# A change to a kernel

A Trainium2 kernel in Tile. Each change is traced through the code before it is run; then its result is given, and at the end why.

## The inputs

From the reference program:

~~~python
D_MODEL = 1024
BATCH = 1
SEQ = 1024
DEPTH = 1
DEC_BATCH = 1
DEC_SEQ = 64
PAST_LEN = 2048
CHUNK = 64
PLE_DIM = 256
SB_WIDTH = D_MODEL // 2
SB_HEAD_DIM = 64
SB_HEADS = SB_WIDTH // SB_HEAD_DIM
SB_BLOCK = 128
SSM_WIDTH = D_MODEL // 2
SSM_GROUP = 16
SSM_GROUPS = SSM_WIDTH // SSM_GROUP
SSM_STATE = 64
D_FF = -(-8 * D_MODEL // (3 * 256)) * 256
IN_WIDTH = 3 * SB_WIDTH + SSM_WIDTH + 2 * D_MODEL
RMS_EPS = 1e-6
kernel_name = 'stickbreak_s5_streaming_step'
~~~

The reference program's inputs, by name, type and shape:

~~~text
x_prompt: float32 [1, 1024, 1024]
x_sample: float32 [1, 64, 1024]
cache_k: float32 [1, 1, 2048, 8, 64]
cache_v: float32 [1, 1, 2048, 8, 64]
state_ssm_re: float32 [1, 1, 32, 64]
state_ssm_im: float32 [1, 1, 32, 64]
p_prompt: float32 [1, 1, 1024, 256]
p_sample: float32 [1, 1, 64, 256]
norm_mix_pre: float32 [1, 1024]
norm_mix_post: float32 [1, 1024]
w_in: float32 [1, 1024, 4096]
ssm_a_re: float32 [1, 32, 64]
ssm_a_im: float32 [1, 32, 64]
ssm_log_dt: float32 [1, 32]
ssm_b_re: float32 [1, 32, 64, 16]
ssm_b_im: float32 [1, 32, 64, 16]
ssm_c_re: float32 [1, 32, 16, 64]
ssm_c_im: float32 [1, 32, 16, 64]
ssm_d: float32 [1, 512]
w_glu: float32 [1, 512, 512]
w_branch_attn: float32 [1, 512, 1024]
w_branch_ssm: float32 [1, 512, 1024]
w_out: float32 [1, 1024, 1024]
norm_ffn_pre: float32 [1, 1024]
norm_ffn_post: float32 [1, 1024]
w_ffn_gate: float32 [1, 1024, 2816]
w_ffn_up: float32 [1, 1024, 2816]
w_ffn_down: float32 [1, 2816, 1024]
norm_ple_pre: float32 [1, 1024]
norm_ple_post: float32 [1, 1024]
w_ple_gate: float32 [1, 1024, 1024]
w_ple_proj: float32 [1, 256, 1024]
~~~

## The kernel

This version passes the check below. Parts that the changes do not touch are left out, as marked.

~~~python
import math
from contextlib import ExitStack
import concourse.bass as bass
import concourse.tile as tile
from concourse import mybir
from concourse.masks import make_identity
F32 = mybir.dt.float32
F32R = mybir.dt.float32r
BF = mybir.dt.bfloat16
AF = mybir.ActivationFunctionType
OP = mybir.AluOpType
PSUM = bass.MemoryType.PSUM
DRAM = bass.MemoryType.DRAM
D = 1024
SEQ = 1024
DEC = 64
TOK = SEQ + DEC
# ... lines 18 to 23 left out
NCH = SEQ // T + 1 + DEC // T
S0 = SEQ // T + 1
CH = ((0, 364), (364, 362), (726, 362))
# ... lines 27 to 35 left out
EH, ED, EK, EW, EO = 'gv', 'g', 'a', 'a', 'a'
DAV = "av"
PD = 2
MAL = dict(pj=("pj", "pj", "z", "z", "z", "av"))
GAL = dict(pj=("pj", "pj", "tr", "tr"))
SAL = dict(pj=("pj", "pj", "av"), tr=("tr", "tr", "z"))
PAL = dict(pj=("z", "z", "z", "pj", "pj"))
XB, ZB = ("pj", "pj", "av", "z"), ("z", "z", "tr", "tr")
WAL = dict(wx=("pj",), wy=("z",), wz=("tr",), wd=("z", "av"))
WO = 6
WL = 2
def order(L, steps, d0, d1, p0, p1, gs, e):
# ... lines 48 to 55 left out
    ev.append((e, 4, "E"))
    return "".join(x[2] for x in sorted(ev))
ORDER = order(L=1.7, steps=(0, 0.23, 0.42, 0.76), d0=-0.09, d1=1.77, p0=-0.36, p1=1.49, gs=(9, 15, 3, 21), e=7)
class Net:
    def __init__(self, ctx, tc, I, O, dbg=None, upto=99):
        self.tc, self.nc, self.I, self.O, self.dbg, self.upto = tc, tc.nc, I, O, dbg or {}, upto
        self.ctx, self.Wx, self.nw, self.cut = ctx, None, 0, 0
    def consts(self):
        nc, tc = self.nc, self.tc
        K = self.K = self.ctx.enter_context(tc.tile_pool(name="K", bufs=1))
        self.dram = self.ctx.enter_context(tc.tile_pool(name="scratch", bufs=1, space=DRAM))
# ... lines 67 to 72 left out
        nc.gpsimd.affine_select(out=self.neg, in_=self.neg, compare_op=OP.is_gt, fill=-1e30,
# ... lines 74 to 76 left out
        for h in range(2):
            nc.gpsimd.affine_select(out=self.negd[h * 64:(h + 1) * 64], in_=self.negd[h * 64:(h + 1) * 64],
                                    compare_op=OP.is_gt, fill=-1e30, base=0, pattern=[[-1, DEC]],
# ... lines 80 to 86 left out
        self.H = K.tile([128, 8, 2, TOK], F32R, name="H")
    def unit(self, src, a, b, hi=None, lo=None, tag="w"):
        nc, W = self.nc, self.W
        raw = W.tile([128, a, b], F32, name="raw", tag=tag + "raw", bufs=self.wb[tag][0])
# ... lines 91 to 103 left out
    def hi_pool(self, out, in_):
        self.nc.gpsimd.tensor_scalar(out, in_, 1.0, 0.0, op0=OP.mult, op1=OP.add)
# ... lines 106 to 119 left out
    def rstd(self, pool, a, b=None):
        nc = self.nc
        y = pool.tile([128, 1], F32, name="rs", tag="rs", bufs=3)[:a.shape[0]]
        self.last_dve = nc.vector.scalar_tensor_tensor(y, a, EPS, self.zero[:a.shape[0]] if b is None else b, op0=OP.add, op1=OP.add)
        self.last_pool = nc.gpsimd.tensor_tensor(y, y, self.mhalf[:a.shape[0]], op=OP.pow)
# ... lines 125 to 131 left out
    def embed_in(self, P):
# ... lines 133 to 136 left out
        raw = [P.tile([128, D], F32, name=f"ur{k}") for k in range(2)]
# ... lines 138 to 142 left out
        pt = P.tile([128, 2, 2, SEQ], F32R, name="pt")
        pts = P.tile([128, 2, 2 * DEC], F32R, name="pts")
        U = []
        for k in range(2):
# ... lines 147 to 149 left out
            U.append(u)
        self.qd = self.dram.tile([TOK, D], F32, name="qd")
# ... lines 152 to 163 left out
        def product(t):
            q = P.tile([128, D], F32, name="q", tag="q", bufs=2)
            for n in range(2):
                s = slice(n * 512, (n + 1) * 512)
                ps = self.ps.tile([128, 512], F32, name="pj", tag="pj")
                if t < 8:
                    c = slice(t * 128, (t + 1) * 128)
                    self.mm3(ps, [(pt[:, k, 0, c], pt[:, k, 1, c], U[k][:, 0, s], U[k][:, 1, s]) for k in range(2)])
                    (nc.scalar.copy if n else nc.vector.tensor_copy)(q[:, s], ps)
# ... lines 173 to 178 left out
    def norm_in(self, P, PE, first):
# ... lines 180 to 184 left out
        for t in range(9):
# ... lines 186 to 199 left out
            nc.vector.scalar_tensor_tensor(xn[:r], x[:r], s, g[:r], op0=OP.mult, op1=OP.mult)
# ... lines 201 to 211 left out
    def hk(self, k, c0=0, n=TOK):
# ... lines 213 to 218 left out
    def fm_iter(self, w, n0, kt, evac, acts=None, chunks=CH, unit=None):
        wh, wl = unit or self.fm_unit(w, n0, kt)
        for ci, (c0, n) in enumerate(chunks):
            ps = self.ps.tile([128, 512], F32, name="pj", tag="pj")[:, :n]
            yield from self.mm3_iter(ps, [(wh[:, k], wl[:, k]) + (self.hk(k, c0, n) if acts is None else
# ... lines 224 to 227 left out
    def cmul(self, eng, dst, x, xs, lr, li, tmp, add=None):
        eng.tensor_tensor(tmp[0], x, lr, op=OP.mult)
        eng.tensor_tensor(tmp[1], xs, li, op=OP.mult)
        if add is None:
            eng.tensor_tensor(dst, tmp[0], tmp[1], op=OP.add)
        else:
            eng.tensor_tensor(tmp[0], tmp[0], tmp[1], op=OP.add)
            eng.tensor_tensor(dst, dst, tmp[0], op=OP.add)
    def ssm_load(self, S):
        nc, I = self.nc, self.I
# ... lines 238 to 242 left out
        braw = S.tile([128, 2, 16, 16], F32, name="braw")
        cn = S.tile([128, 2, 2, 2, 64], F32, name="cn")
        for h in range(2):
            nc.sync.dma_start(ldt[h * 64:(h + 1) * 64],
                              I["ssm_log_dt"][0:1, h * 16:(h + 1) * 16].to_broadcast([64, 16]))
            for r, n in enumerate(("ssm_b_re", "ssm_b_im")):
                nc.sync.dma_start(braw[h * 64:(h + 1) * 64, r],
# ... lines 250 to 254 left out
        self.raw = small, ldt, braw, cn, dT
    def ssm_tables(self, P, S):
        nc, I = self.nc, self.I
        V, A, G = nc.vector, nc.scalar, nc.gpsimd
        small, ldt, braw, cn, dT = self.raw
        ps = self.ps.tile([128, 512], F32, name="z", tag="z")
# ... lines 261 to 267 left out
        are, aim = ar[:, 0], ar[:, 1]
        ps = self.ps.tile([128, 512], F32, name="z", tag="z")
# ... lines 270 to 276 left out
        V.tensor_scalar(dc[:, 1], pv[:, 1], -1.0, None, op0=OP.mult)
# ... lines 278 to 291 left out
        for r, off in ((0, 0.25), (1, 0.0)):
            n = t16()
            V.tensor_scalar(n, ang, 1 / (2 * math.pi), off, op0=OP.mult, op1=OP.add)
            V.tensor_scalar(n, n, MAG, None, op0=OP.add)
            V.tensor_scalar(n, n, MAG, None, op0=OP.subtract)
            w = t16()
            V.scalar_tensor_tensor(w, n, -C1, ang, op0=OP.mult, op1=OP.add)
            V.scalar_tensor_tensor(w, n, -C2, w, op0=OP.mult, op1=OP.add)
            V.scalar_tensor_tensor(w, n, -C3, w, op0=OP.mult, op1=OP.add)
            if r == 0:
                V.tensor_scalar(w, w, math.pi / 2, None, op0=OP.add)
            V.tensor_scalar(w, w, 3.1415925, -3.1415925, op0=OP.min, op1=OP.max)
# ... lines 304 to 311 left out
        V.tensor_scalar(nr, lam[:, 0], 1.0, None, op0=OP.subtract)
# ... lines 313 to 319 left out
        def pair(l, conj=False):
            li = t16(2)
            V.tensor_scalar(li[:, 0], l[:, 1], 1.0 if conj else -1.0, None, op0=OP.mult)
            V.tensor_scalar(li[:, 1], l[:, 1], -1.0 if conj else 1.0, None, op0=OP.mult)
# ... lines 324 to 330 left out
        self.cmul(V, wt[:, :, :, 0], braw, braw[:, ::-1], *bc(fp, 16), tm)
# ... lines 332 to 337 left out
        for i in range(3 + LVL):
# ... lines 339 to 342 left out
            if i >= 2:
                li = P.tile([128, 2, 16], F32, name=f"sqi{i}")
                V.tensor_scalar(li[:, 0], sq[:, 1], -1.0, None, op0=OP.mult)
                V.tensor_copy(li[:, 1], sq[:, 1])
                self.lpow.append((sq[:, 0], li))
# ... lines 348 to 357 left out
    def ssm_response(self, P, S):
# ... lines 359 to 383 left out
        ps = self.ps.tile([128, 512], F32, name="z", tag="z")
        for g4 in range(4):
            nc.tensor.transpose(ps[:, g4 * 128:(g4 + 1) * 128], kt[:, g4 * 128:(g4 + 1) * 128], self.ident)
        ks = S.tile([128, 2, 16, 16], F32, name="ks", tag="tm1")
        V.tensor_copy(ks, ps.rearrange("p (g h c) -> p h g c", g=16, h=2))
        dd = S.tile([16, 32, 16], F32, name="dd", tag="tm0")
        V.tensor_tensor(dd, self.ident[:16, None, :16].to_broadcast([16, 32, 16]),
                        dT[:, :, None].to_broadcast([16, 32, 16]), op=OP.mult)
        ks0 = ks[0:16].rearrange("p h g c -> p (h g) c")
        V.tensor_add(ks0, ks0, dd)
        kd = self.kd = self.dram.tile([16, 32, T, 16], F32, name="kd")
        kv = kd.rearrange("c g n d -> n c g d")
        for n in range(T):
            nc.gpsimd.dma_start(kv[n], ks[n * 16:(n + 1) * 16].rearrange("p h g c -> p (h g) c"))
# ... lines 398 to 403 left out
    def u_proj(self, P):
        nc = self.nc
        self.udr = self.dram.tile([512, T, NCH], F32, name="udr")
        self.ut = P.tile([128, 32, NCH], F32, name="ut")
        src = self.udr.rearrange("(m g c) t n -> m t c g n", m=4, c=16)
        for m in (0, 2, 1, 3):
            us = P.tile([128, T, NCH], F32, name="us", tag="us", bufs=2)
            nc.vector.memset(us[:, :, S0 - 1:S0], 0.0)
            def evac(ci, c0, n, ps, us=us):
                a = c0 // T
                b = min(c0 + n, SEQ) // T
                nc.scalar.activation(us[:, :, a:b].rearrange("p t c -> p c t"),
                                     ps[:, :(b - a) * T].rearrange("p (c t) -> p c t", t=T), AF.Copy)
                if c0 + n > SEQ:
                    nc.scalar.activation(us[:, :, S0:].rearrange("p t c -> p c t"),
                                         ps[:, SEQ - c0:].rearrange("p (c t) -> p c t", t=T), AF.Copy)
            self.fm_cols(self.I["w_in"][0], 3 * SBW + m * 128, 8, evac, chunks=CHU)
# ... lines 421 to 440 left out
    def ssm_scan(self, Q):
# ... lines 442 to 445 left out
        def step(dst, x, n, lv):
# ... lines 447 to 452 left out
            self.cmul(V, dst, x, x[:, ::-1], lr[:, None, :, None].to_broadcast([128, 2, 16, n]),
                      li[:, :, :, None].to_broadcast([128, 2, 16, n]), tt, add=True)
        def cols(a, s, n):
            return hist[:, :, :, a:a + (n - 1) * s + 1:s]
        for b, N in ((0, SEQ // T), (S0, DEC // T)):
# ... lines 458 to 476 left out
    def ssm_out(self, Q, U):
        nc = self.nc
        V, hist = nc.vector, self.hist
        ps = self.ps.tile([128, 512], F32, name="tr", tag="tr")
# ... lines 481 to 492 left out
        self.ydr = self.dram.tile([512, T, NCH], F32, name="ydr")
# ... lines 494 to 506 left out
    def glu(self, P):
        nc = self.nc
        Y, YA, B = [], [], []
        for k in range(4):
            y = P.tile([128, T, NCH], F32, name="y", tag="y", bufs=4)
            nc.sync.dma_start(y, self.ydr[k * 128:(k + 1) * 128])
            ya = P.tile([128, 2, TOK], F32R, name="ya", tag="ya", bufs=4)
            for c0, n0, n in ((0, 0, SEQ // T), (SEQ, S0, DEC // T)):
                h, l = (ya[:, i, c0:c0 + n * T].rearrange("p (c t) -> p t c", t=T) for i in range(2))
                self.split(h, l, y[:, :, n0:n0 + n])
            Y.append(y)
            YA.append(ya)
        for m in range(4):
            s = P.tile([128, TOK], F32, name="sg", tag="sg", bufs=2)
# ... lines 521 to 523 left out
            for c0, n0, n in ((0, 0, SEQ // T), (SEQ, S0, DEC // T)):
# ... lines 525 to 528 left out
            b = P.tile([128, 2, TOK], F32R, name="bs", tag="bs", bufs=4)
            self.split(b[:, 0], b[:, 1], s)
            B.append(b)
        for m in range(8):
            g = P.tile([128, TOK], F32, name="gl", tag="gl", bufs=2)
# ... lines 534 to 536 left out
            self.fm_cols(self.I["w_branch_ssm"][0], m * 128, 4, evac, acts=B)
            nc.sync.dma_start(self.gd[8 + m], g)
    def project_pair(self, PB, PA, j, out):
        nc, P = self.nc, PA
        PJ = PB if j % 2 else PA
        w_in = self.I["w_in"][0]
        qh = P.tile([128, SEQ], F32R, "qh", "hl")
        ql = P.tile([128, SEQ], F32R, "ql", "hl")
        qb = PJ.tile([128, 128], F32, "qb", f"qb{j % 2}")
        nc.gpsimd.memset(qb, 0.0)
        def evac_q(ci, c0, n, ps):
            m = min(n, SEQ - c0)
            nc.scalar.activation(qh[:, c0:c0 + m], ps[:, :m], AF.Copy, scale=0.125)
            nc.vector.scalar_tensor_tensor(ql[:, c0:c0 + m], ps[:, :m], 0.125, qh[:, c0:c0 + m],
                                           op0=OP.mult, op1=OP.subtract)
# ... lines 552 to 555 left out
        if j:
            yield from self.fm_iter(w_in, j * 128, 8, evac_q)
        else:
            x = self.projected(PB.tile([128, 2, SEQ], F32R, "ks", "ks").bitcast(F32).rearrange("p a b -> p (a b)")[:, :TOK], 0)
            for ci, (c0, n) in enumerate(CH):
                evac_q(ci, c0, n, x[:, c0:c0 + n])
        Q = [PJ.tile([128, SEQ], F32R, "qs", f"qs{j % 2}") for h in range(2)]
        for h in range(2):
            for i in range(2):
                nc.sync.dma_start(Q[h][i * 64:(i + 1) * 64].bitcast(F32),
                                  (qh, ql)[i][h * 64:(h + 1) * 64].bitcast(F32))
        kt = P.tile([128, TOK], F32, "kT", "raw")
        if not j:
            self.projected(kt, 1)
        kn = PJ.tile([128, DEC], F32, "kn", f"kn{j % 2}")
        kh = P.tile([128, SEQ], F32R, "kh", "hl")
        kl = P.tile([128, SEQ], F32R, "kl", "hl")
        def evac_k(ci, c0, n, ps):
            m = min(n, SEQ - c0)
            nc.scalar.activation(kh[:, c0:c0 + m], ps[:, :m], AF.Copy)
            if j:
                nc.scalar.activation(kt[:, c0:c0 + n], ps, AF.Copy)
            nc.vector.tensor_sub(kl[:, c0:c0 + m], ps[:, :m], kh[:, c0:c0 + m])
            if m < n:
                nc.vector.tensor_copy(kn, ps[:, m:n])
        if j:
            yield from self.fm_iter(w_in, SBW + j * 128, 8, evac_k)
        else:
            for ci, (c0, n) in enumerate(CH):
                evac_k(ci, c0, n, kt[:, c0:c0 + n])
        self.tok_out(P, kt, 2, 6, j, None)
        K = []
        for h in range(2):
            ks = PB.tile([128, 2, SEQ], F32R, "ks", "ks")
            for i in range(2):
                for r in range(2):
                    nc.sync.dma_start(ks[i * 64:(i + 1) * 64, r].bitcast(F32),
                                      (kh, kl)[r][h * 64:(h + 1) * 64].bitcast(F32))
            K.append(ks)
        vt = P.tile([128, TOK], F32, "vT", "raw")
        def evac_v(ci, c0, n, ps):
            nc.scalar.activation(vt[:, c0:c0 + n], ps, AF.Copy)
        if j:
            yield from self.fm_iter(w_in, 2 * SBW + j * 128, 8, evac_v)
        else:
            self.projected(vt, 2)
        V = [PJ.tile([128, 8, 2, HD], F32R, "vs", f"vs{j % 2}") for _ in range(2)]
        vn = PJ.tile([DEC, 128], F32, "vn", f"vn{j % 2}")
        self.tok_out(P, vt, 3, 7, j, (V, vn))
        out[j] = list(zip(Q, K, V)), (kn, qb, vn)
    def projected(self, x, i):
        self.nc.sync.dma_start(x, self.pp[i])
        return x
    def tok_out(self, P, xt, op, os_, j, v):
        nc = self.nc
        for half in range(2):
            ps = self.ps.tile([128, 512], F32, name="tr", tag="tr")
            for i in range(4):
                c = half * 512 + i * 128
                nc.tensor.transpose(ps[:, i * 128:(i + 1) * 128], xt[:, c:c + 128], self.ident)
            ob = P.tile([128, 4, 128], F32, "ob", "ob")
            nc.vector.tensor_copy(ob, ps.rearrange("p (t d) -> p t d", t=4))
            dst = self.O[op][0, 0].rearrange("(t p) h d -> p t (h d)", p=128)
            nc.sync.dma_start(dst[:, half * 4:half * 4 + 4, j * 128:(j + 1) * 128], ob)
            if v:
                for h in range(2):
                    o = v[0][h][:, half * 4:half * 4 + 4]
                    x = ob[:, :, h * 64:(h + 1) * 64]
                    self.hi_pool(o[:, :, 0], x)
                    nc.gpsimd.tensor_sub(o[:, :, 1], x, o[:, :, 0])
        ps = self.ps.tile([128, 512], F32, name="tr", tag="tr")
        nc.tensor.transpose(ps[:DEC, :128], xt[:, SEQ:], self.ident)
        ob = v[1] if v else P.tile([128, 4, 128], F32, "ob", "ob")[:DEC, 0]
        nc.vector.tensor_copy(ob, ps[:DEC, :128])
        nc.sync.dma_start(self.O[os_][0, 0].rearrange("t h d -> t (h d)")[:, j * 128:(j + 1) * 128], ob)
    def copy(self, e, out, in_):
        if e == 'a':
            self.nc.scalar.activation(out, in_, AF.Copy)
        else:
            self.nc.vector.tensor_copy(out, in_)
# ... lines 636 to 653 stand in the diff
            nb = 2 * (i2 + 1)
            av = None
            parts = []
            carry = [None, None]
            m = (0, 0, 2, 4)[i2]
            for b0, b1 in ((m, nb), (0, m)) if m else ((0, nb),):
                ws = []
                for i in range(2):
                    qi = 2 * i2 + i
                    e1 = min(b1, qi + 1)
                    c0, n = b0 * 128, (e1 - b0) * 128
                    z = self.ps.tile([128, 512], F32, name="z", tag="z")[:, :n]
                    q = qs[:, qi * 128:(qi + 1) * 128]
                    last = b1 == nb
                    for r in range(2):
                        mile = nc.tensor.matmul(z, q, ks[:, r, c0:c0 + n], start=r == 0, stop=r == 1 and not last)
                    self.miles.append(mile)
                    if last:
                        nc.tensor.matmul(z[:, n - 128:], self.identb, self.neg, start=False, stop=True)
                    w, carry[i] = self.stick(P, z, n, carry[i], b0 > 0, EH[i])
                    ws.append(w)
                parts.append((b0, b1, ws))
            av = self.ps.tile([128, 512], F32, name="av", tag="av")[:, :256]
            done, late = 0, None
            for s0, s1, ws in parts:
                for b0 in range(s0, s1, 2):
                    ps = self.ps.tile([128, 512], F32, name="tr", tag="tr")
                    last = b0 + 2 == nb
                    for b in range(b0, b0 + 2):
                        for i, w in enumerate(ws):
                            if b <= 2 * i2 + i:
                                c = (b - b0) * 256 + i * 128
                                nc.tensor.transpose(ps[:, c:c + 128], w[:, (b - s0) * 128:(b - s0 + 1) * 128], self.ident)
                    wh = P.tile([128, 512], F32R, "wth", "wth")
                    wl = P.tile([128, 512], F32R, "wtl", "wtl")
                    for a, b in ((0, 256), (384, 512)) if last else ((0, 512),):
                        nc.scalar.activation(wh[:, a:b], ps[:, a:b], AF.Copy)
                        nc.vector.tensor_sub(wl[:, a:b], ps[:, a:b], wh[:, a:b])
                    todo = [late, (b0, last, wh, wl)]
                    if b0 + 2 < s1:
                        late = todo.pop()
                    else:
                        late = None
# ... lines 697 to 707 stand in the diff
        for wx in (wh, wl):
            for b in range(b0, b0 + 2):
                v = vs[:, b].rearrange("p r d -> p (r d)")
                a = 128 if last and b > b0 else 0
                c = (b - b0) * 256
                done += 1
                self.nc.tensor.matmul(av[:, a:], v, wx[:, c + a:c + 256], start=done == 1, stop=done == 2 * nb)
        return done
    def decode(self, P, j, kn, qb, vn):
        nc = self.nc
        ck, cv = (self.I[n][0, 0].rearrange("(c t p) h d -> c p t (h d)", p=128, t=4)[:, :, :, j * 128:(j + 1) * 128]
                  for n in ("cache_k", "cache_v"))
        carry = None
        o = P.tile([128, DEC], F32, "od", "od")
        for c in (4, 3, 2, 1, 0):
            n = 512 if c < 4 else DEC
            if c < 4:
                kr = P.tile([128, 4, 128], F32, "kr", "kr")
                nc.sync.dma_start(kr, ck[c])
                vc = P.tile([128, 4, 128], F32, "vc", "vc")
                nc.sync.dma_start(vc, cv[c])
                ps = self.ps.tile([128, 512], F32, name="tr", tag="tr")
                for i in range(4):
                    nc.tensor.transpose(ps[:, i * 128:(i + 1) * 128], kr[:, i], self.ident)
                kk = P.tile([128, 512], F32, "kk", "kk")
                self.copy(EK, kk, ps)
            else:
                kk = kn
            z = self.ps.tile([128, 512], F32, name="z", tag="z")[:, :n]
            self.miles.append(nc.tensor.matmul(z, qb, kk, start=True, stop=c < 4))
            if c == 4:
                nc.tensor.matmul(z, self.identb, self.negd, start=False, stop=True)
            w, carry = self.stick(P, z, n, carry, c > 0, ED)
            ps = self.ps.tile([128, 512], F32, name="tr", tag="tr")
            wt = P.tile([128, 512], F32, "wtd", "wtd")
            av = self.ps.tile([128, 512], F32, name="av", tag=DAV)[:, :128]
            if c < 4:
                for i in range(4):
                    nc.tensor.transpose(ps[:, i * 128:(i + 1) * 128], w[:, i * 128:(i + 1) * 128], self.ident)
                self.copy(EW, wt, ps)
                for i in range(4):
                    nc.tensor.matmul(av, vc[:, i], wt[:, i * 128:(i + 1) * 128], start=i == 0, stop=i == 3)
            else:
                nc.tensor.transpose(ps[:DEC, :128], w, self.ident)
                nc.scalar.activation(wt[:DEC, :128], ps[:DEC, :128], AF.Copy)
                nc.tensor.matmul(av, vn, wt[:DEC, :128], start=True, stop=True)
            for h in range(2):
                hs = slice(h * 64, (h + 1) * 64)
                if c == 4:
                    nc.vector.tensor_copy(o[hs], av[hs, hs])
                else:
                    nc.vector.tensor_add(o[hs], o[hs], av[hs, hs])
            yield
# ... lines 761 to 766 stand in the diff
            pass
        self.cut = 0
        for _ in range(G3):
            fill(1)
        def projections():
            for j in range(1, 4):
                yield from self.project_pair(P, pa, j, ops)
                yield
        def decodes():
            for j in range(4):
                yield from self.decode(P, j, *ops[j][1])
        live = {"p": projections(), "d": decodes()}
        self.cut = CUT
        for c in ORDER:
            if c == "E":
                PA.__exit__(None, None, None)
                early()
            elif c == "g":
                with self.hold(HG):
                    fill(1)
            elif c == "p":
                with self.hold(HP):
                    next(live[c], None)
            else:
                if c not in live:
                    j, h = divmod(int(c), 2)
                    live[c] = self.head(P, j, h, *ops[j][0][h])
                next(live[c], None)
        for c in "01234567d":
            for _ in live[c]:
                pass
        self.cut = 0
    def gate_unit(self, m, **kw):
        return self.fm_unit(self.I["w_in"][0], 2048 + m * 128, 8, **kw)
    def gates(self, P, m, unit=None):
        return self.columns(P, 2048 + m * 128, self.gd[m], AF.Sigmoid, unit)
    def columns(self, P, n0, dst, func, unit=None):
        nc = self.nc
        def evac(ci, c0, n, ps):
            g = P.tile([128, 368], F32, name="gs", tag="gs", bufs=2)
# ... lines 807 to 819 stand in the diff
            for i in range(2):
# ... lines 821 to 827 stand in the diff
                G = gates(m + 1)
            def evac(ci, c0, n, ps, m=m, ga=ga, gs=gs):
                v = ga[:, c0:c0 + n]
                nc.vector.tensor_mul(v, ps, v)
                nc.gpsimd.tensor_add(v, v, gs[:, c0:c0 + n])
                p = min(n, SEQ - c0)
                self.split(*self.hk(m, c0, p), v[:, :p])
                if p < n:
                    self.split(self.HS[:, m, :DEC], self.HS[:, m, DEC:], v[:, p:])
            self.fm_cols(self.I["w_branch_attn"][0], m * 128, 4, evac, acts=B)
    def bcast(self, P, name):
        g = (P.pool if hasattr(P, "pool") else P).tile([128, D], F32, name="gb_" + name)
        self.nc.sync.dma_start(g, self.I[name][0:1].to_broadcast([128, D]))
        return g
    def slab(self, src):
        raw = self.W.tile([128, 8, 128], F32, name="raw", tag="wraw", bufs=self.wb["w"][0]).rearrange("p a b -> p (a b)")
        self.nc.sync.dma_start(raw, src)
        return raw
    def tok_unit(self, src):
        u = self.unit(src.rearrange("p (a b) -> p a b", b=128), 8, 128)
        return [x.rearrange("p a b -> p (a b)") for x in u]
    def mm2(self, out, pairs):
        n = len(pairs)
        for i, (x, wh, wl) in enumerate(pairs):
            self.nc.tensor.matmul(out, x, wh, start=i == 0, stop=False)
            self.nc.tensor.matmul(out, x, wl, start=False, stop=i == n - 1)
    def low_rows(self, dst, src, tmp):
        self.nc.scalar.activation(tmp, src[DEC:], AF.Copy)
        self.nc.vector.tensor_add(dst, src[:DEC], tmp)
    def post(self, P, f, gb, xres, x, sq):
        nc = self.nc
        r = x.shape[0]
        ss = P.tile([128, 4], F32, "ss", "ss")[:r]
        for n in range(2):
            nc.scalar.activation(sq[:, n * 512:(n + 1) * 512], f[n], AF.Square, scale=1 / 32.0, accum_out=ss[:, n:n + 1])
        rs = self.rstd(P.pool, ss[:, 0:1], ss[:, 1:2])
        for n in range(2):
            s = slice(n * 512, (n + 1) * 512)
            nc.vector.scalar_tensor_tensor(x[:, s], f[n], rs, gb[:r, s], op0=OP.mult, op1=OP.mult)
        nc.gpsimd.tensor_add(x, x, xres)
    def post_out(self, P, f, cuts, gb, xres, fg, x, out):
        nc = self.nc
        ss = P.tile([128, 4], F32, "ss", "ss")
        for n, s in enumerate(cuts):
            nc.scalar.activation(x[:, s], f[:, s], AF.Square, scale=1 / 32.0, accum_out=ss[:, n:n + 1])
            nc.gpsimd.tensor_mul(fg[:, s], f[:, s], gb[:, s])
            if 0 < n < len(cuts) - 1:
                nc.vector.tensor_add(ss[:, n:n + 1], ss[:, n:n + 1], ss[:, n - 1:n])
        rs = self.rstd(P.pool, ss[:, n:n + 1], ss[:, n - 1:n])
        for n in range(2):
            s = slice(n * 512, (n + 1) * 512)
            nc.vector.scalar_tensor_tensor(x[:, s], fg[:, s], rs, xres[:, s], op0=OP.mult, op1=OP.add)
            nc.sync.dma_start(out[:, s], x[:, s])
    def pre(self, P, x, gb, hi, lo, hook=None):
        nc = self.nc
        r = x.shape[0]
        ss = P.tile([128, 4], F32, "ss", "ss")[:r]
        xn = P.tile([128, D], F32, "xn", "xn")[:r]
        nc.scalar.activation(xn, x, AF.Square, scale=1 / 32.0, accum_out=ss[:, 0:1])
        rs = self.rstd(P.pool, ss[:, 0:1])
        nc.vector.scalar_tensor_tensor(xn, x, rs, gb[:r], op0=OP.mult, op1=OP.mult)
        for k0 in (0, 4):
            ps = self.ps.tile([128, 512], F32, name="tr", tag="tr")
            for k in range(4):
                nc.tensor.transpose(ps[:, k * 128:k * 128 + r], xn[:, (k0 + k) * 128:(k0 + k + 1) * 128], self.ident[:r, :r])
            self.split(hi[:, k0:k0 + 4], lo[:, k0:k0 + 4], ps.rearrange("p (k t) -> p k t", k=4)[:, :, :r])
            if hook:
                hook(k0 // 4, ps)
    def token_sums(self, P, t):
        nc = self.nc
        V = nc.vector
        x1, y = [None, None], [None]
        def put(n, x):
            nc.sync.dma_start(self.tk[n, :, :, t * 128:(t + 1) * 128], x.rearrange("p (k t) -> p k t", k=4))
        def first(r, ps):
            x1[r] = P.tile([128, 512], F32, "x1", f"x{r}")
            nc.scalar.activation(x1[r], ps, AF.Copy)
        def second(r, ps):
            if not r:
                y[0] = P.tile([128, 512], F32, "t1", "t1")
# ... lines 908 to 920 left out
    def mix_slabs(self, P, k0, k1):
        U = []
        for k in range(k0, k1):
            u = P.tile([128, 2, D], F32R, name=f"t{k}")
            self.split(u[:, 0], u[:, 1], self.slab(self.I["w_out"][0, k * 128:(k + 1) * 128]))
            U.append((u[:, 0], u[:, 1]))
        return U
    def mix_out(self, P, U):
        nc = self.nc
        self.x2 = self.dram.tile([TOK, D], F32, name="x2")
        self.tk = self.dram.tile([4, 128, 4, 512], F32, name="tk")
        gb, gp = self.bcast(P, "norm_mix_post"), self.bcast(P, "norm_ffn_pre")
        hooks = {}
        for t in (8, 0, 4, 1, 5, 2, 6, 3, 7):
# ... lines 935 to 941 left out
            for n in range(2):
                s = slice(n * 512, (n + 1) * 512)
                ps = self.ps.tile([128, 512], F32, name="pj", tag="pj")
                if t < 8:
                    self.mm3(ps, [self.hk(k, c0, 128) + (h[:, s], l[:, s]) for k, (h, l) in enumerate(U)])
                    f.append(ps)
                else:
# ... lines 949 to 951 left out
                    f.append(y)
# ... lines 953 to 955 left out
    def wino_tokens(self, PT, P, first):
        if first:
            T = [self.H[:, 0:4, :, 512:SEQ]]
        else:
            T = [PT.tile([128, 4, 2, 512], F32R, name=f"T{n}") for n in (2, 3, 4)]
            two = lambda t: (t[:, :, 0], t[:, :, 1])
            self.B = dict(b11=self.block(0, 0), b21=self.block(1, 0), b22=self.block(1, 1), t1=self.block(0, 1),
# ... lines 963 to 970 left out
    def wino_weights(self, P, w, p, i, sums=True):
        nc, W = self.nc, self.W
        G = nc.gpsimd
        raw, D = [], []
        for r in range(2):
            x = W.tile([128, 4, 256], F32, name="raw", tag="wraw", bufs=2) if i % 2 == 0 else P.tile([128, 4, 256], F32, "raw", "raw")
# ... lines 977 to 985 left out
            raw.append(x)
            D.append((h, l))
# ... lines 988 to 1002 left out
        return D, dict(a11=h(D[0], 0), a12=h(D[1], 0), a22=h(D[1], 1), s1=s1, s2=s2, s3=s3, s4=s4)
# ... lines 1004 to 1053 left out
    def ffn_in(self, PT, P):
# ... lines 1055 to 1057 left out
        A.activation(HD.rearrange("p k (i t) -> p k i t", i=2), self.H[:, :, :, SEQ:], AF.Copy)
        self.ad = self.dram.tile([FF, DEC], F32, name="ad")
        self.sd = self.dram.tile([11, 7, 128, 512], F32, name="sd")
        self.td = self.dram.tile([11, 4, 128, 512], F32, name="td")
        w = [self.I[n][0].rearrange("(k p) n -> p k n", p=128) for n in ("w_ffn_gate", "w_ffn_up")]
        self.ffn_first(P, w, HD, PT)
        B = self.B
        for p in range(1, 11):
            for up in range(2):
                D, a = self.wino_weights(P, w[up], p, 2 * p + up)
                X, Y, Z = (self.ps.tile([128, 512], F32, name=t, tag=t) for t in ("wx", "wy", "wz"))
                Q = self.ps.tile([128, 512], F32, name="wd", tag="wd")[:, :256]
                dec = self.decode_pairs(HD, D)
                self.wino_mm(X, a["a11"], B["b11"], start=True)
                self.wino_mm(Y, a["a12"], B["b21"], start=True)
# ... lines 1073 to 1075 left out
                self.wino_mm(Z, a["s3"], B["t3"], start=True)
                self.wino_mm(X, a["s2"], B["t2"])
                A.activation(c["21"], X, AF.Copy)
                self.decode_rows(Q, dec, 0, 8)
                self.wino_mm(X, a["s1"], B["t1"])
# ... lines 1081 to 1083 left out
                self.wino_mm(X, a["s4"], B["b22"])
                self.wino_mm(Z, a["a22"], B["t4"])
# ... lines 1086 to 1120 left out
    def ffn_down(self, PA, P):
        nc, W = self.nc, self.W
# ... lines 1123 to 1127 left out
            s = P.tile([128, 2, 512], F32, "raw", "raw").rearrange("p a b -> p (a b)")[:, :(k1 - k0) * DEC].rearrange("p (k t) -> p k t", t=DEC)
# ... lines 1129 to 1133 left out
            raw = W.tile([128, 8, 128], F32, name="raw", tag="wraw", bufs=2).rearrange(
                "p (a c) b -> p a (c b)", a=2) if n % 2 else P.tile([128, 2, 512], F32, "raw", "raw")
# ... lines 1136 to 1155 left out
        def copy(d, s):
            def f(i, x):
                A.activation(acc[d + i][:, s], x, AF.Copy)
            return f
# ... lines 1160 to 1166 left out
        B = {}
        def bank(n):
            return self.ps.tile([128, 512], F32, name="z", tag=(XB + ZB)[n])
        self.ps.alias = {}
        rows(0, 16)
        first = []
        for i, q, b, new, end, sq in ((0, (1, 0), 4, True, copy(0, lo), (2, 1, True, q1)),
                                      (1, (0, 0), 0, True, c11, (4, 0, True, q2)),
                                      (2, 3, 0, False, copy(4, lo), None),
                                      (3, 1, 4, True, copy(4, hi), None),
                                      (4, 2, 4, False, c21, None),
                                      (5, 0, 0, False, c22, (4, 0, True, None)),
                                      (6, (1, 1), 0, False, copy(0, hi), (4, 1, False, q3))):
            for p in range(11):
# ... lines 1181 to 1191 left out
                for n in range(4):
                    if new and not p:
                        B[b + n] = bank(b + n)
                    c = slice(n * 128, n * 128 + 128)
                    for j, (x, y) in enumerate(((h, h), (h, l), (l, h))):
                        nc.tensor.matmul(B[b + n], x[:, 0, c], y[:, 1], start=new and p == j == 0, stop=p == 10 and j == 2,
                                         skip_group_check=not new)
                    if p == 10:
                        end(n, B[b + n])
                if (i, p) == (1, 0) or 2 <= i <= 5 and p in (3, 8):
                    self.ple_weight(PA, 0 if i == 1 else 2 * i - 3 + (p == 8))
                if i == 6 and p in (5, 8):
                    self.ps.alias = PAL
                    first.append(self.ple_first(PA, None, len(first)))
        return first
    def ple_weight(self, PA, i):
# ... lines 1208 to 1214 left out
        raw = PA.tile([128, D], F32, "xn", "xn")
# ... lines 1216 to 1218 left out
        self.pw.append((h, l))
# ... lines 1220 to 1223 left out
        r, c0 = 128 if t < 8 else DEC, t * 128
# ... lines 1225 to 1241 left out
        pe = self.W.tile([128, 8, 128], F32, name="raw", tag="wraw", bufs=2).rearrange("p a b -> p (a b)")[:r]
# ... lines 1243 to 1255 left out
                g = pe[:, s]
            nc.scalar.activation(pe[:, s], g, AF.Sigmoid)
            nc.vector.tensor_mul(pe[:, s], pe[:, s], q[:, s])
        out = self.O[0][0, t * 128:(t + 1) * 128] if t < 8 else self.O[1][0]
        if last:
            self.post_out(P, pe, cuts, self.gb[2], x, self.acc[8], xs, out)
        else:
            self.post(P, [pe[:, :512], pe[:, 512:]], self.gb[2], x, pe, xs)
            nc.sync.dma_start(out, pe)
class pools:
    def __init__(self, tc, name, bufs, side="left"):
        self.cm, self.bufs = tc.tile_pool(name=name, bufs=1, reuse_waits="tile", side=side), bufs
    def __enter__(self):
        self.pool = self.cm.__enter__()
        return self
    def __exit__(self, *a):
        return self.cm.__exit__(*a)
    def tile(self, shape, dt, name, tag):
        return self.pool.tile(shape, dt, name=name, tag=tag, bufs=self.bufs[tag])
class psbanks:
    def __init__(self, pool, bufs):
        self.pool, self.bufs, self.alias, self.n = pool, bufs, {}, {}
    def tile(self, shape, dt, name, tag):
        if tag in self.alias:
            i = self.n[tag] = self.n.get(tag, -1) + 1
            tag = self.alias[tag][i % len(self.alias[tag])]
        return self.pool.tile(shape, dt, name=tag, tag=tag, bufs=self.bufs[tag])
def body(tc, I, O, dbg=None, upto=99):
    with ExitStack() as ctx:
        N = Net(ctx, tc, I, O, dbg, upto)
        nc = tc.nc
        N.consts()
        nc.scalar.preload_act_table_set("natural_log_exp_and_others")
        N.gd = N.dram.tile([16, 128, TOK], F32, name="gd")
        W = N.W = ctx.enter_context(tc.tile_pool(name="W", bufs=1))
        N.wb = {"w": (2, 2)}
        N.ps = psbanks(ctx.enter_context(tc.tile_pool(name="ps", bufs=1, space=PSUM)), dict(pj=2, z=3, tr=2, av=1))
        todo = [8 + m for m in range(8)] + list(range(8))
        N.pp = N.dram.tile([3, 128, TOK], F32, name="pp")
        def rest():
            for m in todo[:6]:
                yield from N.gates(W, m)
            for i in range(3):
                yield from N.columns(W, i * SBW, N.pp[i], AF.Copy)
            for m in todo[6:]:
                yield from N.gates(W, m)
        dense = rest()
        def fill(n):
            for _ in range(n):
                next(dense, None)
        def pool(name, side="left"):
            return tc.tile_pool(name=name, bufs=1, reuse_waits="tile", side=side)
        N.ps.alias = SAL
        with pool("in", "right") as P0, pool("emb") as PE:
            first = todo[:2]
            two = [N.gates(W, m, u) for m, u in zip(first, N.norm_in(P0, PE, first))]
            del todo[:2]
        with pool("ssm") as PS:
            with pool("tab") as PT:
                N.ssm_load(PT)
                for _ in range(4):
                    for x in two:
                        next(x, None)
                PU = pool("u", "right")
                pu = PU.__enter__()
                N.u_proj(pu)
                with N.tc.issue_after(N.last_dve.ins), N.tc.issue_after(N.last_pool.ins):
                    N.ssm_tables(PS, PT)
                    N.ssm_chunks(PS)
                    N.ssm_response(PS, PT)
            with pool("toep") as P1:
                N.ssm_toeplitz(P1)
                N.exchange(N.cm.rearrange("p r g n c -> p r g (n c)"), [P1.tile([128, 8, 128], F32, name=f"cx{i}") for i in range(2)])
                N.ssm_scan(pu)
                fill(3 * G1)
                N.ssm_out(P1, pu)
            PU.__exit__(None, None, None)
        fill(3 * G2)
        N.ps.alias = GAL
        with pool("glu") as P:
# ... lines 1336 to 1350 stand in the diff
                fill(48)
        if "o_attn" in N.dbg:
            for j in range(4):
                nc.sync.dma_start(N.dbg["o_attn"][j * 128:(j + 1) * 128], N.oad[j])
        if upto < 2:
            mA[0].__exit__(None, None, None)
            return
        N.ps.alias = MAL
# ... lines 1359 to 1366 stand in the diff
                U += N.mix_slabs(P.pool, WO, 8)
                N.mix_out(P, U)
        with pool("tok", "right") as PT, pools(tc, "ffn1", dict(raw=2, dh=1, dl=1, st=3, s=4, g11=1, g12=1, g21=1, g22=1, u11=1, u21=1,
                                                                  u22=1, q=1, y0=1, y1=1, yo=1)) as P:
            N.ps.alias = WAL
            N.ffn_in(PT, P)
        PA = ctx.enter_context(pools(tc, "acc", dict(ss=4, xr=1, xn=2, hT0=1, hT1=1)))
        with pools(tc, "ffn2", dict(raw=2, dh=1, dl=1), "right") as P:
            A = N.ffn_down(PA, P)
        with pools(tc, "ple", dict(ss=4, hT2=1, xq=1, q=2)) as P:
            for t in range(2, 9 + PD):
                if t < 9:
                    A.append(N.ple_first(PA, P, t))
                if t >= PD:
                    N.ple_second(P, t - PD, *A[t - PD])
_INS = ['x_prompt', 'x_sample', 'cache_k', 'cache_v', 'state_ssm_re', 'state_ssm_im', 'p_prompt', 'p_sample',
        'norm_mix_pre', 'norm_mix_post', 'w_in', 'ssm_a_re', 'ssm_a_im', 'ssm_log_dt', 'ssm_b_re', 'ssm_b_im',
        'ssm_c_re', 'ssm_c_im', 'ssm_d', 'w_glu', 'w_branch_attn', 'w_branch_ssm', 'w_out',
        'norm_ffn_pre', 'norm_ffn_post', 'w_ffn_gate', 'w_ffn_up', 'w_ffn_down',
        'norm_ple_pre', 'norm_ple_post', 'w_ple_gate', 'w_ple_proj']
_OUTS = [(1, SEQ, D), (1, DEC, D), (1, 1, SEQ, 8, HD), (1, 1, SEQ, 8, HD), (1, 1, 32, 64), (1, 1, 32, 64),
         (1, 1, DEC, 8, HD), (1, 1, DEC, 8, HD), (1, 1, 32, 64), (1, 1, 32, 64)]
def kernel(**inputs):
    import numpy as np
    import concourse.bacc as bacc
    from concourse.bass_utils import run_bass_kernel_spmd
    nc = bacc.Bacc("TRN2", target_bir_lowering=False, num_devices=1)
    arrays, I = {}, {}
    for name in _INS:
        a = np.ascontiguousarray(inputs[name])
        arrays[f"in_{name}_dram"] = a
        I[name] = nc.dram_tensor(f"in_{name}_dram", a.shape, mybir.dt.from_np(a.dtype), kind="ExternalInput").ap()
    O = [nc.dram_tensor(f"out_{i}_dram", s, F32, kind="ExternalOutput").ap() for i, s in enumerate(_OUTS)]
    with tile.TileContext(nc, schedule_with_timeline_sim=True) as tc:
        body(tc, I, O)
    r = run_bass_kernel_spmd(nc, [arrays], core_ids=[0])
    return tuple(r.results[0][f"out_{i}_dram"] for i in range(len(_OUTS)))
~~~

## The check

Each version is built for the chip and then run in the instruction-level simulator with its race detector on. The run must end, and the outputs must be finite and agree with the reference within bounds. A version can fail by a data race, a semaphore race, a deadlock, NaN or inf, wrong values, a read of memory that it has not written, or a refusal by the build. The simulator fills memory that was never written with NaN and refuses most reads of bytes that still belong to an earlier tile. Tile gives a tile its slot at its first write; tiles of one tag take their slots in the order in which the code first writes them, while other ready work may be reordered; a deadlock over slots is found when the kernel is built.

## Change 1, to the kernel above

~~~diff
--- before.py
+++ after.py
@@ -636,18 +636,17 @@
     def stick(self, P, z, n, carry, more, e):
         nc = self.nc
         w = P.tile([128, 512], F32, "w", "w")[:, :n]
-        p = P.tile([128, 512], F32, "p", "p")[:, :n]
+        q = P.tile([128, 513], F32, "p", "p")
+        p = q[:, :n]
+        if carry is not None:
+            nc.vector.tensor_copy(q[:, n:n + 1], carry)
         nc.scalar.activation(p, z, AF.Sigmoid, scale=-1.0)
         nc.scalar.activation(w, z, AF.Sigmoid)
         nc.vector.tensor_tensor_scan(p[:, ::-1], p[:, ::-1], self.zero.to_broadcast([128, n]),
-                                     1.0 if carry is None else carry, op0=OP.mult, op1=OP.add)
-        (nc.gpsimd if e == 'g' else nc.vector).tensor_tensor(w[:, :n - 1], w[:, :n - 1], p[:, 1:], op=OP.mult)
-        if carry is not None:
-            nc.vector.tensor_tensor(w[:, n - 1:], w[:, n - 1:], carry, op=OP.mult)
-        if more:
-            carry = P.tile([128, 1], F32, "cy", "cy")
-            nc.vector.tensor_copy(carry, p[:, 0:1])
-        return w, carry
+                                     1.0 if carry is None else q[:, n:n + 1], op0=OP.mult, op1=OP.add)
+        m = n if carry is not None else n - 1
+        (nc.gpsimd if e == 'g' else nc.vector).tensor_tensor(w[:, :m], w[:, :m], q[:, 1:m + 1], op=OP.mult)
+        return w, q[:, 0:1]
     def head(self, P, j, h, qs, ks, vs):
         nc = self.nc
         for i2 in range(4):
@@ -697,11 +696,10 @@
                     for x in todo:
                         if x:
                             done = self.weigh(av, vs, x, nb, done)
-            ot = P.tile([64, 256], F32, "ot", "ot")
-            o = P.tile([64, 256], F32, "o", "o")
-            self.copy(EO, ot, av[64:128])
-            nc.vector.tensor_add(o, av[:64], ot)
-            nc.sync.dma_start(self.oad[j][h * 64:h * 64 + 64, i2 * 256:(i2 + 1) * 256], o)
+            o = P.tile([128, 256], F32, "o", "o")
+            self.copy(EO, o, av)
+            for i in range(2):
+                nc.sync.dma_start((self.oad, self.oal)[i][j][h * 64:h * 64 + 64, i2 * 256:(i2 + 1) * 256], o[i * 64:(i + 1) * 64])
             yield
     def weigh(self, av, vs, x, nb, done):
         b0, last, wh, wl = x
@@ -761,6 +759,7 @@
         nc.sync.dma_start(self.oad[j][:, SEQ:], o)
     def attention(self, P, PA, fill, early):
         self.oad = [self.dram.tile([128, TOK], F32, name=f"oad{j}") for j in range(4)]
+        self.oal = [self.dram.tile([128, SEQ], F32, name=f"oal{j}") for j in range(4)]
         ops, self.miles = {}, []
         pa = PA.__enter__()
         for _ in self.project_pair(P, pa, 0, ops):
@@ -807,13 +806,18 @@
             nc.scalar.activation(g[:, :n], ps, func)
             nc.sync.dma_start(dst[:, c0:c0 + n], g[:, :n])
         yield from self.fm_iter(self.I["w_in"][0], n0, 8, evac, unit=unit)
-    def branch(self, P, k, raw, chunks):
+    def branch(self, P, PB, k, chunks):
+        raw = PB.tile([128, TOK], F32, "braw", "braw")
         b = P.pool.tile([128, 2, TOK], F32R, name=f"ba{k}")
         for c0, n in chunks:
+            m = min(n, SEQ - c0)
             self.nc.sync.dma_start(raw[:, c0:c0 + n], self.oad[k][:, c0:c0 + n])
+            low = PB.tile([128, 512], F32, "blow", "blow")[:, :m]
+            self.nc.sync.dma_start(low, self.oal[k][:, c0:c0 + m])
+            self.nc.vector.tensor_add(raw[:, c0:c0 + m], raw[:, c0:c0 + m], low)
             self.split(b[:, 0, c0:c0 + n], b[:, 1, c0:c0 + n], raw[:, c0:c0 + n])
         return b
-    def merge(self, P, B, raw):
+    def merge(self, P, B, PB):
         nc = self.nc
         def gates(m):
             g = [P.tile([128, TOK], F32, n, n) for n in ("ga", "gs")]
@@ -821,7 +825,7 @@
                 nc.sync.dma_start(g[i], self.gd[8 * i + m])
             return g
         G = gates(0)
-        B = B + [self.branch(P, 3, raw, CH)]
+        B = B + [self.branch(P, PB, 3, CH)]
         for m in range(8):
             ga, gs = G
             if m < 7:
@@ -1336,15 +1340,14 @@
             N.glu(P)
         mA, Braw = [], []
         def early():
-            p = pools(tc, "mrgA", dict(braw=1))
+            p = pools(tc, "mrgA", dict(braw=1, blow=1))
             mA.append(p)
             P = p.__enter__()
             for k in range(3):
-                raw = P.tile([128, TOK], F32, "braw", "braw")
-                Braw.append(N.branch(P, k, raw, ((0, TOK),)))
+                Braw.append(N.branch(P, P, k, ((0, 512), (512, TOK - 512))))
         PAA = pools(tc, "attA", dict(hl=2, qb0=1, qs0=2, raw=1, vs0=2, vn0=1, ob=2, kn0=1))
-        with pools(tc, "att", dict(qs1=2, vs1=2, vn1=1, kn1=1, qb1=1, ks=3, w=6, p=3, cy=6, wth=2, wtl=2,
-                                   ot=1, o=1, od=1, kr=1, vc=1, kk=1, wtd=1), "right") as P:
+        with pools(tc, "att", dict(qs1=2, vs1=2, vn1=1, kn1=1, qb1=1, ks=3, w=6, p=3, wth=2, wtl=2,
+                                   o=2, od=1, kr=1, vc=1, kk=1, wtd=1), "right") as P:
             N.ps.alias = {}
             N.attention(P, PAA, fill, early)
             with N.hold(1):
@@ -1359,8 +1362,7 @@
         with pool("wout", "right") as PW:
             N.HS = PW.tile([128, 8, 2 * DEC], F32R, name="HS")
             with pools(tc, "mrgB", dict(braw=1, ga=2, gs=2)) as P:
-                raw = mA[0].tile([128, TOK], F32, "braw", "braw")
-                N.merge(P, Braw, raw)
+                N.merge(P, Braw, mA[0])
                 U = N.mix_slabs(PW, 0, WO)
             mA[0].__exit__(None, None, None)
             with pools(tc, "mix", dict(ss=4, xo=2, xn=2, xr=2, x0=1, x1=1, t1=1, t2=1)) as P:
~~~

### Trace

1. The diff, hunk by hunk.
- `stick`: tag "p" grows from 512 to 513 columns. The "cy" tile disappears, the old carry is copied into `q[:, n:n+1]`, and the returned carry is `q[:, 0:1]`, a view of the "p" tile.
- `head`: `ot` and the add go. One `o` [128,256] is copied from `av`, and two DMAs go to `oad[j]` and the new `oal[j]`.
- `attention`: four DRAM tiles `oal` [128, SEQ].
- `branch`, `merge`: raw comes from `PB`, with a new tag "blow" [128,512], a load of `oal` and an add.
- `body`: `blow=1` in mrgA, chunks `((0,512),(512,576))`; in "att" `cy=6` and `ot` go, `o` becomes 2, `p=3` stays.

2. Arithmetic of `stick`. With no carry and n=512, the scan runs over columns 511 to 0 with initial 1.0, then w[0:511] is multiplied by q[1:512]. Column n-1 of w keeps its sigmoid, as before. With a carry, q[512] holds it, the scan starts from it, and w[0:512] times q[1:513] covers the last column with the carry. Decode's c=4 has n=64 and no carry. The values are the old ones. Column n is read only when it was written, so no NaN comes from it.

3. Operand legality. The scan's initial value is a [128,1] fp32 SBUF view in the same tile, at column n, outside the scanned range. The multiply on GpSimd for 'g' reads only SBUF. The copy on Vector followed by the scan on Vector is a same-engine read after write; Tile tracks both accesses of the one tile and issues the wait. This closes.

4. `head` output. `self.copy('a', o, av)` is a ScalarE read of PSUM [128,256] into SBUF. Rows 0 to 63 (v high part) go to `oad`, rows 64 to 127 (v low part) to `oal`. For h=0 and h=1 rows 0..63 and 64..127 of each DRAM tile are written, and for i2=0..3 columns 0..1023. Decode writes only `oad[j][:, SEQ:]`, already summed from its own `o`, so `oal` needs no columns past SEQ.

5. `branch`. Chunk (0,512): m=512. Chunk (512,576): m=min(576,512)=512, so blow fits exactly and columns 1024..1087 keep the plain load. For k=3 over CH: m=364, 362, 298. The add on raw[:, c0:c0+m] follows both loads by tracked dependencies. "blow" with one buffer rotates only after its add, which comes before the next chunk's load in code. Every tag used exists in mrgA. Closed.

6. Space. attA per partition: hl 8192, qb0 512, qs0 8192, raw 4352, vs0 8192, vn0 512, ob 4096, kn0 256, in all 34304 bytes. mrgA at "E", which follows attA's exit: three ba tiles 26112, braw 4352, blow 2048, in all 32512. It fits in the room vacated. In "att", o twice 1024 replaces ot and o. The "p" growth is one small padding step three times, against six small cy tiles removed.

7. Lifetime of the carry. Before, `carry` was its own tile with six slots, and the "p" tile died within its own `stick` call. Now the "p" tile stays alive until the next `stick` of the same sequence runs `nc.vector.tensor_copy(q[:, n:n+1], carry)`. That copy is itself the first write of the next "p" tile, so it needs a new slot while the old one is held. Are three slots enough?

8. One head alone. For i2=0 and 1, m=0: two calls, no carry read. For i2=2, m=2, nb=6: calls A0 and A1 (blocks from 2), then B0 and B1 (blocks 0 to 2). A0 takes slot 0, A1 slot 1, B0 slot 2 with its copy reading A0. A0 then dies and B1 takes slot 0 while A1 is read. Three slots suffice, and exactly three are needed when B0 is first written. i2=3 with m=4 is the same. No carry crosses the `yield` of `head`.

9. Decode alone. c=4 takes a slot, c=3 takes a second and reads the first, and so on: two live at a time. But `decode` yields after each c, with `carry` still to be read by the next c. After c=4, 3, 2 and 1 one "p" tile remains live across the `yield`.

10. Interleaving. `for c in ORDER` advances `live["d"]` and the heads '0' to '7' in turn, all with the same pool `P` and tag "p". Say decode has done c=4 and a head's i2=2 step comes next. Decode's tile D4 holds slot 0 until decode c=3's copy. A0 takes slot 1, A1 slot 2. B0's first write needs a fourth slot. A0 is released only after B0's copy reads it. A1 is released only after B1's copy, later than B0 in the tag. D4 is released only after D3's copy, and D3 is later still in the same tag. First writes of one tag go in code order, so none of the three can be freed before B0: a closed cycle.

11. Does ORDER hold such a place? The body of `order` is left out, so the exact string cannot be formed. Its arguments include d0=-0.09 and d1=1.77 beside four head steps (0, 0.23, 0.42, 0.76), and events are sorted by time. There are twenty decode yields over four j. Only if every group of five d's stood together, or with just i2=0 or 1 steps inside, would no carry meet a two-part head step. The spacing parameters and the generator's yield per c point to spreading; the former `cy=6` also allowed for carries held across yields.

12. Could the final loop save it? It drains each generator whole, heads first and then "d"; any head left with i2=2 or 3 while decode is mid-way repeats the same cycle. Reordering other ready work does not help, since the cycle consists of slot waits and true reads.

13. Weighing. Values, operands, DRAM producers and space close. The carry held inside a three-slot "p" tag, across decode's yield and beside a head that needs all three, gives a slot deadlock found at build. The remaining doubt is the unprinted order string. The forecast is a deadlock.

Verdict before the run: it deadlocks (chance of passing: 14 in 100).

### Result

The version deadlocked.

~~~text
DeadlockException: Deadlock detected!
Tile qb_4411 (needed by I-4412, InstMemset from kernel.py::546) is waiting for a slot of tag 'qb0' of pool 'attA' (bufs=1); all of that tag's slots are held by qb_3259.
Tile qb_5591 (needed by I-5592, InstMemset from kernel.py::546) is waiting for a slot of tag 'qb1' of pool 'att' (bufs=1); all of that tag's slots are held by qb_3479.
Tile kr_4321 (needed by I-4322, InstDMACopy from kernel.py::724) is waiting for a slot of tag 'kr' (without tag= or offset=, a tile's tag is its name) of pool 'att' (bufs=1); all of that tag's slots are held by kr_4083.
Tile p_3881 (needed by I-3883, InstActivation from kernel.py::643) is waiting for a slot of tag 'p' (without tag= or offset=, a tile's tag is its name) of pool 'att' (bufs=3); all of that tag's slots are held by p_3827, p_3862, p_3872.
Tile vc_4323 (needed by I-4324, InstDMACopy from kernel.py::726) is waiting for a slot of tag 'vc' (without tag= or offset=, a tile's tag is its name) of pool 'att' (bufs=1); all of that tag's slots are held by vc_4085.
Tile z_4038 (needed by I-4039, InstMatmult from kernel.py::668) is waiting for a slot of tag 'z' (without tag= or offset=, a tile's tag is its name) of pool 'ps' (bufs=3); all of that tag's slots are held by z_3877, z_3887, z_4028.
Tile ks_3997 (needed by I-3998, InstDMACopy from kernel.py::592) is waiting for a slot of tag 'ks' (without tag= or offset=, a tile's tag is its name) of pool 'att' (bufs=3); all of that tag's slots are held by ks_3310, ks_3315, ks_3992.
Tile wh_4415 (needed by I-4417, InstActivation from kernel.py::103) is waiting for a slot of tag 'whi' of pool 'W' (bufs=2); all of that tag's slots are held by wh_4005, wh_4364.
Tile vT_4002 (needed by I-4082, InstActivation from kernel.py::597) is waiting for a slot of tag 'raw' of pool 'attA' (bufs=1); all of that tag's slots are held by kT_3643.
[cut]
~~~

## Trying a fix

Step 10 found it. Creation order makes p_3881 the first second-part tile B0, whose activation is I-3883. The held p_3862 and p_3872 are A0 and A1, and p_3827 is likely decode's carry. Carries need storage outside "p"; `return w, q[:, 0:1]` is the fault. The message is cut.

~~~diff
--- before.py
+++ after.py
@@ -647,5 +647,8 @@
         m = n if carry is not None else n - 1
         (nc.gpsimd if e == 'g' else nc.vector).tensor_tensor(w[:, :m], w[:, :m], q[:, 1:m + 1], op=OP.mult)
-        return w, q[:, 0:1]
+        if more:
+            carry = P.tile([128, 1], F32, "cy", "cy")
+            nc.vector.tensor_copy(carry, p[:, 0:1])
+        return w, carry
     def head(self, P, j, h, qs, ks, vs):
         nc = self.nc
@@ -1347,5 +1350,5 @@
                 Braw.append(N.branch(P, P, k, ((0, 512), (512, TOK - 512))))
         PAA = pools(tc, "attA", dict(hl=2, qb0=1, qs0=2, raw=1, vs0=2, vn0=1, ob=2, kn0=1))
-        with pools(tc, "att", dict(qs1=2, vs1=2, vn1=1, kn1=1, qb1=1, ks=3, w=6, p=3, wth=2, wtl=2,
+        with pools(tc, "att", dict(qs1=2, vs1=2, vn1=1, kn1=1, qb1=1, ks=3, w=6, p=3, cy=3, wth=2, wtl=2,
                                    o=2, od=1, kr=1, vc=1, kk=1, wtd=1), "right") as P:
             N.ps.alias = {}
~~~

Each "p" tile now dies inside its own `stick`. At most three carries are live, decode's and a head's two, so `cy=3` suffices. With 32-byte padding, three "cy" slots and the growth of three "p" tiles cost 192 bytes, exactly what six "cy" tiles took, while a fourth "p" would add 2080. The fused multiply and the split output stay. The remaining risk is a fault the deadlock hid. Chance of passing: 86 in 100.

The patched version passed the check.

The run confirms that the patched version builds and agrees with the reference in the simulator; it was not run on a chip. The patch cures the fault. It gives up carrying through a view of "p" and takes one extra copy per passed carry, but keeps the widened multiply and the split output. That p_3827 is decode's remains a guess about the left-out `order`. Storage outside "p" is not the only remedy, as the try's "Carries need storage outside "p"" has it: by the count of step 10, a fourth "p" slot would also break the cycle, at more space, but no run tried it. No run tested `cy=3` against another count, and the 32-byte padding sum was not checked separately.

## Why change 1 failed

A slot stays held until the last reader of its tile, and tiles of one tag are first written in code order. The second half is stated with the check. The message lists the holders but not why they hold; the first half is borne out by the patch, which takes the carries out of "p", keeps `p=3` and passes. Before the change, the carry was copied into its own "cy" tile inside the same `stick` call, so no "p" tile outlived its call and three slots were enough.

On a chip. The build stops while the instructions are being ordered, so no program exists and nothing reaches a chip.

The trace in hindsight. Step 10 decided it, and steps 7 to 9 supply counts that recount correctly. Step 7's "That copy is itself the first write of the next "p" tile" holds for the order of the code; the message names an InstActivation as the instruction needing the slot. The two write different columns, and the cycle is unchanged, since the copy needs that tile as well. Step 11 rested on the left-out body of `order` and on a guess from its arguments; the result settles that an older "p" tile was held when a two-part head step came. That this tile is decode's is likely, and which chunk it belongs to stays open. The trace named no second fault, and the patched version showed none.

To carry over. When a small carried value becomes a view of a rotating work tile, count the tiles of that tag alive until each next reader, adding up all generators that share the pool across their yields, add the tile about to be written, and compare the sum with `bufs`.
